# A change to a kernel

A Trainium2 kernel in Tile. Each change is traced through the code before it is run; then its result is given, and at the end why.

## The inputs

From the reference program:

~~~python
D_MODEL = 1024
BATCH = 1
SEQ = 256
DEPTH = 2
HEAD_DIM = 64
ROT_DIM = HEAD_DIM // 4
ROPE_THETA = 500000.0
DIL_GROUPS = ((128, 1), (512, 4), (2048, 16))
HEADS_PER_DIL_GROUP = 2
N_HEADS_A = len(DIL_GROUPS) * HEADS_PER_DIL_GROUP
N_HEADS_B = 6
N_HEADS_M = 4
MOBA_BLOCK = 256
MOBA_TOPK = 3
MOBA_Q_CHUNK = 32
N_MEM = 256
D_FF = 4 * D_MODEL
N_BRANCH = 3
WIDTH_A = N_HEADS_A * HEAD_DIM
WIDTH_A_OUT = HEADS_PER_DIL_GROUP * HEAD_DIM
WIDTH_B = N_HEADS_B * HEAD_DIM
WIDTH_M = N_HEADS_M * HEAD_DIM
D_IN = 3 * WIDTH_A + 3 * WIDTH_B + WIDTH_M + N_BRANCH * D_MODEL
RMS_EPS = 1e-6
NEG_INF = -1e30
DEPTH_2 = 1
GRID_W = 64
CTX_LEN = 256
MLA_HEADS = 8
QK_NOPE = 128
QK_ROPE = 64
V_DIM = 128
Q_LORA = 384
KV_LORA = 256
ROPE_BASE = 10000.0
ROPE_PAIRS = QK_ROPE // 4
Q_BLOCK = 128
ATTN_SCALE = (QK_NOPE + QK_ROPE) ** -0.5
MLA_WIDTH = MLA_HEADS * V_DIM
ML_HEADS = 4
ML_INNER = 1024
ML_HEAD_DIM = ML_INNER // ML_HEADS
QKV_BLOCK = 4
QKV_NBLK = ML_INNER // QKV_BLOCK
def setup_inputs(seed=0):
    out = dict(first_inputs(seed))
    for name, value in second_inputs(seed + 1).items():
        if name != "x":
            out[name + "_2"] = value
    return out
def setup_inputs(seed=0):
    import zlib
    import numpy as np
    out = dict(_drawn_inputs(seed))
    spreads = {}
    factors = {'norm_mix': 2.823,
     'norm_mem': 8.0,
     'ctx_2': 3.395,
     'b_mod_2': 3.679,
     'norm1_2': 8.0,
     'q_norm_2': 8.0,
     'w_uq_2': 3.277,
     'kv_norm_2': 8.0,
     'conv_b_2': 8.0,
     'w_gate_2': 2.681,
     'ml_norm_2': 47.966,
     'ml_skip_2': 8.0,
     'norm2_2': 8.0,
     'final_norm_2': 7.953}
    for name, (base, spread) in spreads.items():
        noise = np.random.default_rng([zlib.crc32(name.encode()), seed]).standard_normal(out[name].shape)
        drawn = base * np.exp(spread * noise) if base else spread * noise
        out[name] = jnp.asarray(drawn.astype(out[name].dtype))
    for name, factor in factors.items():
        out[name] = (out[name] * factor).astype(out[name].dtype)
    return out
~~~

## The kernel

This version passes the check below. Parts that the changes do not touch are left out, as marked.

~~~python
from contextlib import ExitStack
import numpy as np
import concourse.bass as bass
import concourse.tile as tile
from concourse import mybir
from concourse._compat import with_exitstack
FT = mybir.dt.float32
FR = mybir.dt.float32r
AF = mybir.ActivationFunctionType
OP = mybir.AluOpType
AX = mybir.AxisListType
PSUM = bass.MemoryType.PSUM
NEG = -1e30
EPS = 1e-6
PIECE = 512
WR = 4
WH = 4
FA = 3.0
FM = 2.0
PTB = 1
EW = 12
# ... lines 22 to 29 stand in the diff
    cols, parts = {}, []
    n = 0
    def add(name, a):
        nonlocal n
        a = np.asarray(a, f).reshape(P, -1)
        cols[name] = (n, n + a.shape[1])
        n += a.shape[1]
        parts.append(a)
# ... lines 38 to 40 left out
    dil = np.stack([cau & (q - k <= 128), cau & ((q - k) % 4 == 0), cau & ((q - k) % 16 == 0)], 1)
# ... lines 42 to 44 left out
    C = np.zeros((64, 256), f)
    S = np.zeros((64, 256), f)
    for h, pos in enumerate((np.repeat(np.arange(4, dtype=f), 64), np.tile(np.arange(64, dtype=f), 4))):
        a = (pos[:, None] * inv2).astype(f).T
        for half in range(2):
            r = slice(h * 32 + half * 16, h * 32 + half * 16 + 16)
            C[r] = np.cos(a)
# ... lines 52 to 54 left out
    add("ones", np.ones((P, P)))
    add("C2", np.concatenate([C, C]))
# ... lines 57 to 84 left out
def pair_tiles(w):
    K, N = w.shape
    return np.ascontiguousarray(w.reshape(K // 128, 128, N // 256, 256).transpose(2, 1, 0, 3))
def lay_out(i):
# ... lines 89 to 91 left out
    def act_t(x):
        return np.ascontiguousarray(x.reshape(256, 8, 128).transpose(2, 1, 0))
    o["xT"] = act_t(g["x"][0])
    o["memT"] = act_t(g["mem"][0])
    o["ctxT"] = act_t(g["ctx_2"][0])
    wg = np.zeros((128, 24, 32), f)
    wg[:, :, :16] = g["w_gate_2"][0].reshape(24, 128, 16).transpose(1, 0, 2)
    blk = lambda w: w[0].reshape(8, 128, 4).transpose(1, 0, 2).reshape(128, 32)
    parts = [feat(g["norm_mix"]), feat(g["norm_mem"]), feat(g["norm_mlp"]), feat(g["norm_final"]),
# ... lines 101 to 103 left out
             np.tile(g["b_gate_2"].reshape(1, 16), (128, 1)),
             blk(g["w_qblk_2"]), blk(g["w_kblk_2"]), blk(g["w_vblk_2"]),
             g["w_router_2"][0].reshape(8, 128, 16).transpose(1, 0, 2).reshape(128, 128), wg.reshape(128, -1)]
    o["vecs"] = np.ascontiguousarray(np.concatenate(parts, 1))
    assert o["vecs"].shape[1] == vec_layout()[1]
    o["consts"] = shape_constants()[0]
    w_in = g["w_in"]
    o["w_qkv"] = np.ascontiguousarray(w_in[:, :, :2560].reshape(2, 2, 4, 128, 5, 512).transpose(0, 4, 1, 3, 2, 5))
# ... lines 112 to 118 stand in the diff
    w2 = g["w_in_2"][0]
    kr = w2[:, 640:704]
    o["w_in2"] = pair_tiles(np.concatenate([w2[:, 704:1728], w2[:, 384:640], kr, kr, w2[:, :384], w2[:, 1728:]], 1))
    uq = g["w_uq_2"][0].reshape(384, 8, 192)
    uq = np.concatenate([uq[:, :, :128].reshape(384, 1024), uq[:, :, 128:].reshape(384, 512)], 1)
    o["w_uq"] = np.ascontiguousarray(uq.reshape(3, 128, 3, 512).transpose(2, 1, 0, 3))
    ukv = g["w_ukv_2"][0].reshape(256, 8, 2, 128).transpose(0, 2, 1, 3).reshape(256, 2048)
    o["w_ukv"] = np.ascontiguousarray(ukv.reshape(2, 128, 2, 1024).transpose(2, 1, 0, 3))
    o["w_out2"] = pair_tiles(g["w_out_2"][0])
    o["w_mod"] = np.ascontiguousarray(
        g["w_mod_2"][0].reshape(8, 128, 3, 2048).transpose(2, 0, 1, 3))
    for n in ("gate", "up", "down"):
        o["w_e_" + n] = np.ascontiguousarray(g["w_e_%s_2" % n][0])
    last = g["w_e_down_2"][0, 15].reshape(8, 128, 4, 4, 64)
    o["w_e_last"] = np.ascontiguousarray(last.transpose(3, 1, 0, 2, 4).reshape(4, 128, 2, 1024))
    return o
class Filler:
    def __init__(self):
        self.q = []
    def add(self, gen):
        self.q.append(gen)
        return gen
    def fill(self, us):
        while us > 0 and self.q:
            try:
                us -= next(self.q[0]) or 0.0
            except StopIteration:
                self.q.pop(0)
# ... lines 147 to 161 left out
def drain(gen):
    for _ in gen:
        pass
@with_exitstack
def fused_kernel(ctx: ExitStack, tc: tile.TileContext, I, out):
    nc = tc.nc
    V, A, G, PE = nc.vector, nc.scalar, nc.gpsimd, nc.tensor
    ctx.enter_context(tc.manual_schedule(engines={mybir.EngineType.PE}))
    F = Filler()
    cst = ctx.enter_context(tc.tile_pool(name="cst", bufs=1))
    per = ctx.enter_context(tc.tile_pool(name="per", bufs=1))
    sm = ctx.enter_context(tc.tile_pool(name="sm", bufs=4))
    ws = ctx.enter_context(ExitStack())
    wrp = ctx.enter_context(tc.tile_pool(name="wrp", bufs=WR, reuse_waits="tile"))
# ... lines 176 to 179 left out
    ccols, csplit = shape_constants()[1:]
    vcols, nv = vec_layout()
    nc_all = I["consts"].shape[1]
    cbuf = cst.tile([128, csplit], FT, name="cbuf")
    nvw = vcols["wgt"][0]
    vbuf = cst.tile([128, nvw], FT, name="vbuf")
    xT = per.tile([128, 8, 256], FT, name="xT")
    modT = per.tile([128, 2, 48], FT, name="modT")
    sc1 = per.tile([128, 3, 8], FT, name="sc1")
    mhalf = cst.tile([128, 8], FT, name="mhalf")
    V.memset(mhalf, -0.5)
    b1 = ctx.enter_context(ExitStack())
    b1p = b1.enter_context(tc.tile_pool(name="b1p", bufs=1, side="right"))
    mbuf = b1p.tile([128, nc_all - csplit], FT, name="mbuf")
# ... lines 194 to 196 left out
    def vc(n, j=0, w=1):
        o = vcols[n][0] + j
        return vbuf[:, o:o + w]
    ident = cv("ident")
    ones = cv("ones")
    def mm(o, l, r, st, sp):
        PE.matmul(o, l, r, start=st, stop=sp, skip_group_check=True)
    def acc_tile(nm):
        return accp.tile([128, 512], FT, tag="acc", name=nm)
    def fl_tile(nm):
        return flp.tile([128, 512], FT, tag="fl", name=nm)
    def wk_tile(nm):
        return wk.tile([128, 1024], FT, tag="wk", name=nm)
    def pair(o):
        return o.rearrange("p (m n) -> p m n", m=2)
    def both(row):
        return row[:, None, :].to_broadcast([128, 2, 256])
    def load_w(src):
        K, n = src.shape[1], src.shape[2]
        t = wrp.tile([128, 2048], FT, tag="wr", name="wr")
        v = t[:, :K * n].rearrange("p (k n) -> p k n", k=K)
        nc.sync.dma_start(out=v, in_=src)
        return v
    share = [0.0, 0.0]
    def pieces(v):
        K, n = v.shape[1], v.shape[2]
        step = max(1, PIECE // n)
        for k0 in range(0, K, step):
            k1 = min(K, k0 + step)
            for n0 in range(0, n, PIECE):
                n1 = min(n, n0 + PIECE)
                src = v[:, k0:k1, n0:n1]
                hi = whl.tile([128, PIECE], FR, tag="whi", name="whi")
                lo = whl.tile([128, PIECE], FR, tag="wlo", name="wlo")
                sz = (k1 - k0) * (n1 - n0)
                hv = hi[:, :sz].rearrange("p (k n) -> p k n", k=k1 - k0)
                lv = lo[:, :sz].rearrange("p (k n) -> p k n", k=k1 - k0)
                A.copy(hv, src)
                share[1] += share[0]
                if share[1] >= 1:
                    share[1] -= 1
                    G.tensor_tensor(lv, src, hv.bitcast(FT), op=OP.subtract)
                else:
                    V.tensor_tensor(lv, src, hv.bitcast(FT), op=OP.subtract)
                yield k0, k1, n0, hv, lv
    def three(o, wh, wl, xh, xl, st, sp):
        mm(o, wh, xh, st, False)
        mm(o, wh, xl, False, False)
        mm(o, wl, xh, False, sp)
    def w_stationary(v, xs, o):
        xh, xl = xs
        K, n = v.shape[1], v.shape[2]
        for k0, k1, _, hv, lv in pieces(v):
            for k in range(k0, k1):
                for m in range(n // 128):
                    ms = slice(m * 128, (m + 1) * 128)
                    three(o[:, m * 256:(m + 1) * 256], hv[:, k - k0, ms], lv[:, k - k0, ms], xh[:, k], xl[:, k],
                          k == 0 and m == 0, k == K - 1)
                yield 0.33 * (n // 128)
    def x_stationary(v, xs, os_, ks=None, first=True, last=True):
        xh, xl = xs
        K, n = v.shape[1], v.shape[2]
        koff = ks or 0
        for k0, k1, _, hv, lv in pieces(v):
            for k in range(k0, k1):
                for t in range(2):
                    ts_ = slice(t * 128, (t + 1) * 128)
                    kk = k + koff
                    st, sp = first and k == 0, last and k == K - 1
                    if isinstance(os_, tuple):
                        ov, st = os_[0][:, t * n:(t + 1) * n], st and t == 0
                    else:
                        ov = os_[t]
                    mm(ov, xh[:, kk, ts_], hv[:, k - k0], st, False)
# ... lines 271 to 276 stand in the diff
            V.tensor_tensor(lo, src, hi.bitcast(FT), op=OP.subtract)
        else:
            A.activation(hi, src, AF.Copy, scale=scale)
            V.scalar_tensor_tensor(lo, src, scale, hi.bitcast(FT), op0=OP.mult, op1=OP.subtract)
    def square_sum(xv, K, ssum, tp):
        for k in range(K):
            if k == 0:
                A.square(ssum, xv[:, 0])
# ... lines 285 to 301 stand in the diff
    nv0 = vcols["bg"][0]
    kmT = [b1p.tile([128, 2, 256], FT, name=f"kmT{l}") for l in range(2)]
# ... lines 304 to 343 stand in the diff
                stat["rc"] = rstd_cols(ssum, 1024, "mix")
            elif c == 1:
                stat["rb"] = lp.tile([128, 256], FT, tag="rb", name="rb", bufs=2)
                bcast_rows(stat["rc"], stat["rb"])
        zq = [ap.tile([128, 1792], FT, tag="zq", name=f"zq{t}", bufs=2) for t in range(2)]
# ... lines 349 to 364 left out
        def qkv(c):
            zt = [(fl_tile if c % 2 == 0 else acc_tile)(f"z{t}") for t in range(2)]
            for half in range(2):
                yield from x_stationary(load_w(I["w_qkv"][l, c, half]), xs, zt, half * 4, half == 0, half == 1)
            stats(c)
            for a, b, kind, d in segs:
# ... lines 371 to 373 left out
                for t in range(2):
                    dst = (zq[t] if kind == "z" else va[:, t])[:, d + s - a:d + e - a]
# ... lines 376 to 379 left out
        def heads_t(b0, nb, q):
# ... lines 381 to 385 left out
            A.activation(qkT[:, b0:b0 + nb], ps[:, :nb * 256].rearrange("p (b n) -> p b n", n=256), AF.Copy,
                         scale=0.125 if q else 1.0)
# ... lines 388 to 392 left out
            V.tensor_tensor(gv, pair(o), both(stat["rb"]), op=OP.mult)
# ... lines 394 to 425 left out
        PT = {}
        def pt_tile(nm):
            PT[nm] = ap.tile([128, 2304], FT, tag="PT", name="PT" + nm, bufs=PTB)
# ... lines 429 to 432 left out
                ps = wk_tile("sc")
# ... lines 434 to 454 left out
                ps = wk_tile("sc")
# ... lines 456 to 475 left out
                ps = wk_tile("sc")
# ... lines 477 to 493 left out
        def pv_dil():
            otile()
            pt = PT["a"].rearrange("p (b n) -> p b n", b=6)
            po = acc_tile("pva")
            for hs in range(2):
                ov = po[hs * 64:hs * 64 + 64]
# ... lines 500 to 504 left out
        def pv_cau():
            pt = PT["b"].rearrange("p (b n) -> p b n", b=6)
            for b in range(3):
                po = acc_tile("pvb")
# ... lines 509 to 514 left out
        def pv_mem():
            pt = PT["m"][:, :2048].rearrange("p (h k n) -> p h k n", h=4, k=2)
            for b in range(2):
                po = acc_tile("pvm")
# ... lines 519 to 524 left out
        for c in range(3):
            drain(qkv(c))
# ... lines 527 to 532 left out
        def second_heads():
            F.need(c4)
            F.fill(2.5)
# ... lines 536 to 538 left out
            F.fill(FA)
# ... lines 540 to 542 left out
        F.fill(2.5)
        pend, post = None, None
        for pre, (S, T), after in units + [(None, (None, None), None)]:
# ... lines 546 to 548 left out
            F.fill(FA)
# ... lines 550 to 554 left out
                post = pend[2]
            pend = (T, p, after)
        F.fill(2.0)
        post()
        F.fill(1e9)
        oh, ol = oT["h"], oT["l"]
# ... lines 561 to 569 stand in the diff
                    for m in range(2):
                        ms = slice(m * 128, (m + 1) * 128)
                        three(po[b][:, m * 256:(m + 1) * 256], hv[:, k - k0, ms], lv[:, k - k0, ms], oh[:, k], ol[:, k],
                              k in (0, 1, 4) and m == 0, k in (0, 3, 5))
            u = [ap.tile([128, 2, 256], FT, tag=f"u{b}", name=f"u{b}") for b in range(3)]
            for b in range(3):
                V.scalar_tensor_tensor(u[b], gat[:, b * 8 + 2 * mp_:b * 8 + 2 * mp_ + 2], 1.0, pair(po[b]),
                                       op0=OP.add, op1=OP.mult)
            G.tensor_tensor(u[0], u[0], u[1], op=OP.add)
            V.tensor_tensor(u[0], u[0], u[2], op=OP.add)
# ... lines 580 to 650 stand in the diff
        o = vcols["c"][0]
        cc = vbuf[:, o:o + 16].rearrange("p (v k) -> p v k", v=2)
        A.activation(th, cc, AF.Tanh, scale=0.5)
        V.scalar_tensor_tensor(cs, th, 1.0, cc, op0=OP.add, op1=OP.mult)
        st = b1p.tile([128, 8, 32], FT, name="cst8")
        V.memset(st, 0.0)
        V.tensor_scalar(st[:, :, 0:2], cs.rearrange("p v k -> p k v"), 0.5, None, op0=OP.mult)
        for r in range(3):
            o = fl_tile("mod")
            for k in range(8):
                w = load_w(I["w_mod"][r, k][:, None, :])
                for g in range(4):
                    mm(o[32 * g:32 * g + 32, :], st[:, k], w[:, 0, g * 512:(g + 1) * 512], k == 0, k == 7)
                yield 0.9
            s = b1p.tile([128, 512], FT, tag="modr", name="modr", bufs=1)
            A.copy(s, o)
            yield 0.0
            ps = fl_tile("modt")
            for b in range(4):
                PE.transpose(ps[:, b * 128:(b + 1) * 128], s[:, b * 128:(b + 1) * 128], ident)
            pv = ps.rearrange("p (b g x) -> p g b x", b=4, g=4)
            for v in range(2):
                V.tensor_tensor(modT[:, v, r * 16:(r + 1) * 16].rearrange("p (g b) -> p g b", g=4), pv[:, :, :, v],
                                vc("b_mod", r * 16, 16).rearrange("p (g b) -> p g b", g=4), op=OP.add)
            yield 0.3
# ... lines 676 to 689 stand in the diff
    lb_ps = fl_tile("lb0")
    for k in range(8):
        mm(lb_ps[:, 0:16], sh2[:, k:k + 1].to_broadcast([128, 128]), vc("wrt", k * 16, 16), k == 0, k == 7)
    V.tensor_copy(lb0, lb_ps[:, 0:16])
    def pool(st, nm, side="left"):
        return st.enter_context(tc.tile_pool(name=nm, bufs=1, side=side, reuse_waits="tile"))
    rot = [(i + 16) % 32 for i in range(32)]
    def rope2(src, dsts, tp):
        r = tp.tile([128, 256], FT, tag="rp0", name="rp0", bufs=2)
        V.stream_shuffle(r, src, rot)
        V.tensor_tensor(r, r, cv("S2"), op=OP.mult)
        u = tp.tile([128, 256], FT, tag="rp1", name="rp1", bufs=2)
# ... lines 702 to 724 stand in the diff
        kvh = tp.tile([128, 2, 256], FR, tag="kvh", name="kvh")
        kvl = tp.tile([128, 2, 256], FR, tag="kvl", name="kvl")
        for k in range(2):
            split_x(o[:, k * 256:(k + 1) * 256], kvh[:, k], kvl[:, k], vc("kvn", k))
        ss = tp.tile([128, 256], FT, tag="ssum", name="sskv", bufs=2)
        square_sum(pair(o), 2, ss, tp)
        yield None
        if s == 0:
            o = fl_tile("p5")
            yield from w_stationary(load_w(I["w_in2"][5][:, :, 0:128]), xs, o)
            A.copy(kpe, o[:, 0:256])
        wkk = load_w(I["w_ukv"][0])
        rkb = tp.tile([128, 256], FT, tag="rb", name="rkb", bufs=2)
        for mp_ in range(2):
            os_ = []
            for m in (2 * mp_, 2 * mp_ + 1):
                o = fl_tile("kn")
                yield from w_stationary(wkk[:, :, m * 256:(m + 1) * 256], (kvh, kvl), o)
                os_.append(o)
                if m == 0:
                    rkv = rstd_cols(ss, 256, "kv")
                elif m == 1:
                    bcast_rows(rkv, rkb)
            for i in range(2):
                m = 2 * mp_ + i
                V.tensor_tensor(kn[:, 2 * m:2 * m + 2], pair(os_[i]), both(rkb), op=OP.mult)
            yield None
        wvv = load_w(I["w_ukv"][1])
        for n in range(2):
            os_ = [fl_tile(f"v{t}") for t in range(2)]
# ... lines 755 to 766 left out
        ss = tp.tile([128, 256], FT, tag="ssum", name="ssq", bufs=2)
# ... lines 768 to 773 left out
            t = tp.tile([128, 256], FT, tag="sq", name="sq", bufs=2)
# ... lines 775 to 777 left out
        rqb = tp.tile([128, 256], FT, tag="rb", name="rqb", bufs=2)
# ... lines 779 to 799 left out
    def ml_features(xs, xc, qT, kT, ktm, vex, gc, tp):
# ... lines 801 to 821 left out
        def products(f):
            res = []
            for i, n in enumerate(("wv4", "wq4", "wk4")):
# ... lines 825 to 833 left out
                keep = (None, qT, kT)[i]
# ... lines 835 to 841 left out
        def spread(f, res):
# ... lines 843 to 855 left out
            A.activation(ktm[:, :, f * 128:(f + 2) * 128], ps[:, 512:1024].rearrange("p (t n) -> p t n", t=2), AF.Copy,
                         scale=0.0625)
        prev = None
        for f in (0, 2, 4, 6):
            cur = products(f)
# ... lines 861 to 864 left out
            prev = cur
# ... lines 866 to 871 left out
        ps = acc_tile("gtm")
# ... lines 873 to 882 left out
        A.activation(lf, lf, AF.Exp, scale=-1.0)
        A.activation(lf, lf, AF.Ln, bias=1.0)
        V.tensor_scalar(mn, fv, 0.0, None, op0=OP.min)
        V.tensor_tensor(lf, mn, lf, op=OP.subtract)
        yield 0.3
        yield None
        ps = acc_tile("cum")
# ... lines 890 to 897 left out
    def mlstm(qT, kT, hm, tp):
# ... lines 899 to 921 left out
        for d in range(2):
            m0 = tp.tile([128, 4], FT, name=f"m0{d}")
            V.memset(m0, 0.0)
            mprev.append(m0)
        for st in range(4):
            for d in range(2):
                s, t = order[d][st]
                sl = slice(4 * d, 4 * d + 4)
                e = ce[:, st, d]
                mp = mprev[d]
# ... lines 932 to 937 left out
                if st < 3:
                    ml = tp.tile([128, 4], FT, tag="mlast", name="mlast", bufs=2)
# ... lines 940 to 949 left out
        F.fill(FS[0])
        def states(h, C):
            for st in (1, 2):
                for d in range(2):
                    ps = wk_tile("cst")
                    for s_ in ((0, 1) if st == 1 else (2,)):
                        s, t = order[d][s_]
                        vw = tp.tile([128, 257], FT, tag="vw", name="vw", bufs=3)
                        A.activation(vw, vex[s][:, t, h], AF.Copy, scale=ce[:, s_, d, h:h + 1])
                        for dt_ in range(2):
                            mm(ps[:, dt_ * 512:dt_ * 512 + 257],
                               ktm[s][:, t, h * 256 + dt_ * 128:h * 256 + dt_ * 128 + 128], vw, s_ != 1, s_ != 0)
                    pv = ps.rearrange("p (a n) -> p a n", a=2)[:, :, 0:257]
                    nw = tp.tile([128, 2, 257], FT, tag="C", name="C", bufs=6)
                    if st == 1:
                        A.copy(nw, pv)
                    else:
                        V.scalar_tensor_tensor(nw, C[d][0], ce[:, 2, d, 4 + h:5 + h], pv, op0=OP.mult, op1=OP.add)
                    C[d].append(nw)
                    yield
        def scores(h, t, C):
            ts_ = slice(t * 128, (t + 1) * 128)
            ps = acc_tile("S")
            for dt_ in range(2):
                mm(ps[:, 0:128], qT[:, 2 * h + dt_, ts_], kT[:, 2 * h + dt_, ts_], dt_ == 0, dt_ == 1)
            it = wk_tile("inter")
            di = sm.tile([128, 2], FT, tag="di", name="di")
            rr = sm.tile([128, 2], FT, tag="rr", name="rr")
            c_ = sm.tile([128, 2], FT, tag="c_", name="c_")
            sw = []
# ... lines 980 to 985 stand in the diff
                x = tp.tile([128, 128], FT, tag=f"sw{d}", name="sw", bufs=2)
# ... lines 987 to 994 stand in the diff
                    i1 = tp.tile([128, 256], FT, tag="i1", name="i1", bufs=1)
                    A.copy(i1, o[:, 0:256])
                V.scalar_tensor_tensor(di[:, d:d + 1], o[:, 256:257], e[:, 8 + h:9 + h], di[:, d:d + 1], op0=OP.mult,
                                       op1=OP.add)
            V.scalar_tensor_tensor(di, di, -1.0, di, op0=OP.mult, op1=OP.max)
            for d in range(2):
                e = ce[:, sts[d], d]
                V.tensor_tensor(di[:, d:d + 1], di[:, d:d + 1], e[:, 12 + h:13 + h], op=OP.max)
            V.reciprocal(rr, di)
            for d in range(2):
                e = ce[:, sts[d], d]
# ... lines 1006 to 1008 left out
            V.tensor_scalar(hv, hv, c_[:, 0:1], None, op0=OP.mult)
            V.scalar_tensor_tensor(hv, i1, c_[:, 1:2], hv, op0=OP.mult, op1=OP.add)
            def turn():
# ... lines 1012 to 1014 left out
                def last():
                    mm(ps[:, 256:512], pt, vex[1][:, t, h, 0:256], True, True)
                    V.tensor_tensor(hv, ps[:, 256:512], hv, op=OP.add)
                return last
            return turn
        Cs = [([], []) for _ in range(4)]
        gens = [states(h, Cs[h]) for h in range(4)] + [iter(())]
        for _ in gens[0]:
            F.fill(FS[1])
        turn = None
        for h in range(4):
            for t in range(2):
                nxt = scores(h, t, Cs[h])
                if turn:
                    last = turn()
# ... lines 1030 to 1037 left out
        last = turn()
# ... lines 1039 to 1043 left out
        A.activation(dst, pair(o), AF.Tanh, scale=0.5)
        yield None
    def readout(hm, xc, tzg, m2, tp):
# ... lines 1047 to 1054 left out
        G.tensor_tensor(ss, ss, mhalf, op=OP.pow)
        for h in range(4):
            for t in range(2):
                hv = hm[:, t, h * 256:(h + 1) * 256]
                V.tensor_scalar(hv, hv, ss[:, t * 4 + h:t * 4 + h + 1], None, op0=OP.mult)
        F.fill(7.0)
        for j in range(4):
# ... lines 1062 to 1074 left out
            sl = slice(2 * j, 2 * j + 2)
            V.scalar_tensor_tensor(u, tzg[0][:, sl], 1.0, u, op0=OP.add, op1=OP.mult)
            V.scalar_tensor_tensor(m2[:, sl], tzg[1][:, sl], 1.0, u, op0=OP.add, op1=OP.mult)
    def mla(xs, qn, qp, m2, yh, yl, tga, tp):
        scale = float(192 ** -0.5)
# ... lines 1080 to 1084 left out
        PT = {}
        def unit(j, t):
            ts_ = slice(t * 128, (t + 1) * 128)
            def S():
# ... lines 1089 to 1096 left out
                nm = sm.tile([128, 2], FT, tag="nml", name="nml")
# ... lines 1098 to 1118 left out
        def pv(j):
# ... lines 1120 to 1127 left out
            V.scalar_tensor_tensor(u, tg[j], 1.0, pair(o), op0=OP.add, op1=OP.mult)
            sl = slice(2 * j, 2 * j + 2)
            V.scalar_tensor_tensor(u, m2[:, sl], 0.5, u, op0=OP.mult, op1=OP.add)
            A.activation(yh[:, sl], u, AF.Copy, scale=0.5)
            V.scalar_tensor_tensor(yl[:, sl], u, 0.5, yh[:, sl].bitcast(FT), op0=OP.mult, op1=OP.subtract)
        pend, post = None, None
        for n in range(9):
            S, T = unit(n // 2, n % 2) if n < 8 else (None, None)
            p = S() if S else None
            F.fill(FM)
            if post is not None:
# ... lines 1139 to 1145 left out
        F.fill(2.0)
# ... lines 1147 to 1149 left out
    kn = [bp.tile([128, 8, 256], FT, name="kn0"), None]
    vt = [bp.tile([128, 2, 1024], FT, name="vt0"), None]
    kpe = [bp.tile([128, 256], FT, name="kpe0"), None]
    x2p = pool(b2, "x2p")
    ch = x2p.tile([128, 8, 256], FR, tag="xc", name="ch")
    cl = x2p.tile([128, 8, 256], FR, tag="hm", name="cl")
# ... lines 1156 to 1165 stand in the diff
    xs = (hh, hl)
    mlx = ctx.enter_context(ExitStack())
    mlx2 = ctx.enter_context(ExitStack())
    mx_ = pool(mlx2, "mlx")
    ktm = [mx_.tile([128, 2, 1024], FT, name=f"ktm{s}") for s in range(2)]
    vex = [mx_.tile([128, 2, 4, 257], FT, name=f"vex{s}") for s in range(2)]
    gc = [mx_.tile([128, 4, 2, 8], FT, name=f"gc{s}") for s in range(2)]
    with ExitStack() as es:
        fp = pool(es, "b2c")
        xcc = fp.tile([128, 8, 256], FT, name="xcc")
        def ctx_path():
            yield from in_turn(ml_features((ch, cl), xcc, None, None, ktm[0], vex[0], gc[0], fp),
# ... lines 1178 to 1193 stand in the diff
    yst = ctx.enter_context(ExitStack())
    yp = pool(yst, "yp", "right")
    tzg = [yp.tile([128, 8, 256], FT, tag=n, name="t" + n) for n in ("yh", "yl")]
    with ExitStack() as es:
        qp_ = pool(es, "b2q")
        qT = qp_.tile([128, 8, 256], FT, name="qT")
        kT = qp_.tile([128, 8, 256], FT, name="kT")
        share[0] = SH2
        gates = [tanh_pair(7 + 8 * i + j, xs, tzg[i][:, 2 * j:2 * j + 2]) for j in range(4) for i in range(2)]
        with ExitStack() as e2:
            mlf = ml_features(xs, xc, qT, kT, ktm[1], vex[1], gc[1], pool(e2, "b2f"))
            drain(in_turn(mlf, (c for g in gates[:NG] for c in g)))
        share[0] = SH3
        for g in gates[NG:]:
            F.add(g)
        F.fill(2.0)
        with ExitStack() as e2:
            mlstm(qT, kT, hm, pool(e2, "b2m"))
        F.fill(1e9)
# ... lines 1213 to 1220 left out
    with ExitStack() as es:
        tp = pool(es, "b2k")
        g1 = F.add(keys_values(1, xs, kn[1], vt[1], kpe[1], tp))
# ... lines 1224 to 1226 left out
    yh = yp.tile([128, 8, 256], FR, tag="yh", name="y2h")
    yl = yp.tile([128, 8, 256], FR, tag="yl", name="y2l")
    with ExitStack() as es:
        mla(xs, qn, qp, m2, yh, yl, x2p.tile([128, 8, 256], FT, tag="xc", name="tga"), pool(es, "b2l"))
# ... lines 1231 to 1237 left out
    def load_e(upto):
        while nxt[0] < min(upto, len(order_e)):
# ... lines 1240 to 1243 left out
                t = wrp.tile([128, 2048], FT, tag="wr", name="wr").rearrange("p (k n) -> p k n", k=2)
            if (e, n) == (15, "down"):
                src = I["w_e_last"][q]
            else:
                src = I["w_e_" + n][e, q * 256:(q + 1) * 256].rearrange("(k p) f -> p k f", p=128)
# ... lines 1249 to 1253 left out
    rt = ctx.enter_context(tc.tile_pool(name="rt", bufs=1, side="right", reuse_waits="tile"))
# ... lines 1255 to 1262 left out
    def token_side(j):
# ... lines 1264 to 1268 left out
        if j > 1:
            a, b = (0, 768) if j == 2 else (768, 1024)
            for t in range(2):
                sq = scr[:, t * 768:(t + 1) * 768]
# ... lines 1273 to 1278 left out
    for j in range(4):
        o = fl_tile("wo2")
        drain(w_stationary(wo2[j], (yh, yl), o))
# ... lines 1282 to 1289 left out
    rc = rt.tile([128, 2], FT, name="rc2")
# ... lines 1291 to 1301 left out
    nm = rt.tile([128, 2], FT, name="rnm")
    den = rt.tile([128, 2], FT, name="rden")
    aff = rt.tile([128, 2, 16], FT, name="aff")
    V.tensor_reduce(nm, lb, axis=AX.X, op=OP.max, negate=True)
# ... lines 1306 to 1310 left out
    hth = yp.tile([128, 2, 1024], FR, tag="yh", name="hth")
    htl = yp.tile([128, 2, 1024], FR, tag="yl", name="htl")
    for t in range(2):
        fv = scr[:, 2048 + t * 1024:2048 + (t + 1) * 1024]
        A.activation(fv, xtok[t], AF.Copy, scale=rc[:, t:t + 1])
# ... lines 1316 to 1325 left out
    ps = acc_tile("affT")
# ... lines 1327 to 1330 left out
    with tc.tile_pool(name="tk", bufs=1, reuse_waits="tile") as tp:
# ... lines 1332 to 1341 left out
        pre = tp.tile([16, 256], FT, name="prev")
        one = tp.tile([16, 256], FT, name="onev")
        need = tp.tile([16, 1], FT, name="need")
        V.memset(one, 1.0)
        V.tensor_scalar(eq, aT, th, None, op0=OP.is_equal)
        V.scalar_tensor_tensor(gt, aT, th, one, op0=OP.is_gt, op1=OP.mult, accum_out=need)
        V.tensor_tensor_scan(pre, one, eq, 0.0, op0=OP.mult, op1=OP.add)
        V.tensor_scalar(need, need, -1.0, 32.0, op0=OP.mult, op1=OP.add)
        V.scalar_tensor_tensor(eq, pre, need, eq, op0=OP.is_le, op1=OP.mult)
        V.tensor_tensor(gt, gt, eq, op=OP.add)
        V.tensor_tensor_scan(pre, one, gt, 0.0, op0=OP.mult, op1=OP.add)
        V.tensor_tensor(pre, pre, gt, op=OP.mult)
        ps = acc_tile("slot")
# ... lines 1355 to 1364 left out
            o = (fl_tile if d % 2 else acc_tile)("xs")
# ... lines 1366 to 1405 left out
    for e in range(16):
# ... lines 1407 to 1438 left out
        for q in range(4):
# ... lines 1440 to 1447 left out
            ps_ = slice((q % 2) * 64, (q % 2) * 64 + 64)
# ... lines 1449 to 1451 left out
            if q == 1:
                for k in (0, 2, 4, 6):
# ... lines 1454 to 1456 left out
                    else:
                        sq = mo.tile([128, 256], FT, tag="sq", name="sq", bufs=2)
                        A.square(sq, xT[:, k])
                        G.tensor_tensor(sse, sse, sq, op=OP.add)
            if q == 2:
# ... lines 1462 to 1464 left out
                fin = w[:, 0:2]
# ... lines 1466 to 1471 left out
    for k in (1, 3, 5, 7):
        residual(k)
        sq = mo.tile([128, 256], FT, tag="sqo", name="sq", bufs=4)
        A.square(sq, xT[:, k])
        sqs.append(sq)
    G.tensor_tensor(sqs[0], sqs[0], sqs[1], op=OP.add)
    V.tensor_tensor(sqs[2], sqs[2], sqs[3], op=OP.add)
# ... lines 1479 to 1514 left out
~~~

## The check

Each version is built for the chip and then run in the instruction-level simulator with its race detector on. The run must end, and the outputs must be finite and agree with the reference within bounds. A version can fail by a data race, a semaphore race, a deadlock, NaN or inf, wrong values, a read of memory that it has not written, or a refusal by the build. The simulator fills memory that was never written with NaN and refuses most reads of bytes that still belong to an earlier tile. Tile gives a tile its slot at its first write; tiles of one tag take their slots in the order in which the code first writes them, while other ready work may be reordered; a deadlock over slots is found when the kernel is built.

## Change 1, to the kernel above

~~~diff
--- before.py
+++ after.py
@@ -22,8 +22,9 @@
 SH1 = 0.34
 SH2 = 0.34
 SH3 = 0.25
-NG = 3
-FS = (4.0, 0.4, 1.0, 1.0)
+NG = 1
+FX = (8.0, 5.0, 10.0)
+FS = (2.0, 0.4, 0.4, 0.8)
 def shape_constants():
     f = np.float32
     P = 128
@@ -112,7 +113,7 @@
     o["w_gates"] = np.stack([pair_tiles(w_in[l, :, 2560:]) for l in range(2)])
     o["w_prj"] = np.stack([pair_tiles(np.concatenate([g["w_proj_a"][l], g["w_proj_b"][l], g["w_proj_m"][l]]))
                            for l in range(2)])
-    o["w_out"] = np.stack([pair_tiles(g["w_out"][l]) for l in range(2)])
+    o["w_out"] = np.ascontiguousarray(g["w_out"].reshape(2, 4, 2, 128, 1024).transpose(0, 1, 3, 2, 4))
     o["w_mkv"] = np.stack([pair_tiles(g["w_mem_kv"][l]) for l in range(2)])
     o["w_up"] = np.stack([pair_tiles(g["w_up"][l]) for l in range(2)])
     o["w_down"] = np.ascontiguousarray(g["w_down"].reshape(2, 16, 2, 128, 1024).transpose(0, 1, 3, 2, 4))
@@ -271,6 +272,25 @@
                     mm(ov, xh[:, kk, ts_], lv[:, k - k0], False, False)
                     mm(ov, xl[:, kk, ts_], hv[:, k - k0], False, sp)
                 yield 1.3 * n / 512
+    def out_banks():
+        dw = [wk_tile(f"dn{j}") for j in range(2)]
+        return [dw[j // 2][:, (j % 2) * 512:(j % 2) * 512 + 512] for j in range(4)]
+    def accumulate(w, dn, xh, xl, kx, first, last):
+        def one(k, m, hv, lv, m0, kk):
+            ms = slice((m - m0) * 128, (m - m0 + 1) * 128)
+            three(dn[m // 2][:, (m % 2) * 256:(m % 2) * 256 + 256], hv[:, kk, ms], lv[:, kk, ms], xh[:, kx + k],
+                  xl[:, kx + k], first and k == 0 and m % 2 == 0, last and k == 1)
+        if last:
+            for q in range(4):
+                for k0, k1, _, hv, lv in pieces(w[:, :, q * 256:(q + 1) * 256]):
+                    for m in (2 * q, 2 * q + 1):
+                        for k in range(k0, k1):
+                            one(k, m, hv, lv, 2 * q, k - k0)
+        else:
+            for k0, k1, n0, hv, lv in pieces(w):
+                for k in range(k0, k1):
+                    for m in range(n0 // 128, n0 // 128 + hv.shape[2] // 128):
+                        one(k, m, hv, lv, n0 // 128, k - k0)
     def split_x(src, hi, lo, scale=None):
         if scale is None:
             A.copy(hi, src)
@@ -285,17 +305,17 @@
             else:
                 t = tp.tile([128, 256], FT, tag="sq", name="sq", bufs=2)
                 A.square(t, xv[:, k])
-                V.tensor_tensor(ssum, ssum, t, op=OP.add)
-    def rstd_cols(ssum, n, nm):
-        ps = acc_tile("ps_" + nm)
+                G.tensor_tensor(ssum, ssum, t, op=OP.add)
+    def rstd_cols(ssum, n, nm, bank=None):
+        ps = (bank or acc_tile)("ps_" + nm)
         for t in range(2):
             mm(ps[:, t:t + 1], ssum[:, t * 128:(t + 1) * 128], ones[:, 0:1], t == 0, True)
         r = sm.tile([128, 2], FT, tag="rc_" + nm, name="rc_" + nm, bufs=2)
         V.tensor_scalar(r, ps[:, 0:2], 1.0 / n, EPS, op0=OP.mult, op1=OP.add)
         G.tensor_tensor(r, r, mhalf[:, 0:2], op=OP.pow)
         return r
-    def bcast_rows(col2, dst):
-        ps = acc_tile("ps_bc")
+    def bcast_rows(col2, dst, bank=None):
+        ps = (bank or acc_tile)("ps_bc")
         for t in range(2):
             mm(ps[:, t * 128:(t + 1) * 128], col2[:, t:t + 1].to_broadcast([128, 128]), ident, t == 0, True)
         V.tensor_copy(dst, ps[:, 0:256])
@@ -304,40 +324,69 @@
     vm = [b1p.tile([128, 2, 256], FT, name=f"vm{l}") for l in range(2)]
     with tc.tile_pool(name="memp", bufs=1) as mp:
         memT = mp.tile([128, 8, 256], FT, name="memT")
-        nc.sync.dma_start(out=vbuf[:, :nv0], in_=I["vecs"][:, :nv0])
-        nc.sync.dma_start(out=memT, in_=I["memT"])
-        wkm = load_w(I["w_mkv"][0, 0])
-        nc.scalar.dma_start(out=cbuf, in_=I["consts"][:, :csplit])
-        rc = None
-        for l in range(2):
+        nc.scalar.dma_start(out=vbuf[:, :nv0], in_=I["vecs"][:, :nv0])
+        wkm = wrp.tile([128, 2048], FT, tag="wr", name="wr").rearrange("p (k n) -> p k n", k=8)
+        for k in range(0, 8, 2):
+            nc.sync.dma_start(out=memT[:, k:k + 2], in_=I["memT"][:, k:k + 2])
+            nc.sync.dma_start(out=wkm[:, k:k + 2], in_=I["w_mkv"][0, 0][:, k:k + 2])
+        nc.sync.dma_start(out=cbuf, in_=I["consts"][:, :csplit])
+        def mem_side(l, o, w):
             mh = mp.tile([128, 8, 256], FR, tag="mh", name="mh")
             ml = mp.tile([128, 8, 256], FR, tag="ml", name="ml")
-            for k in range(8):
-                split_x(memT[:, k], mh[:, k], ml[:, k], vc("g_mem", l * 8 + k))
-            o = fl_tile("kmem")
-            drain(w_stationary(wkm if l == 0 else load_w(I["w_mkv"][l, 0]), (mh, ml), o))
-            o2 = fl_tile("vmem")
-            drain(x_stationary(load_w(I["w_mkv"][l, 1]), (mh, ml), (o2,)))
-            if rc is None:
-                ssum = mp.tile([128, 256], FT, name="mssum")
-                square_sum(memT, 8, ssum, mp)
-                rc = rstd_cols(ssum, 1024, "mem")
-                rb = mp.tile([128, 256], FT, name="mrb")
-                bcast_rows(rc, rb)
-                nc.sync.dma_start(out=xT, in_=I["xT"])
-                nc.scalar.dma_start(out=vbuf[:, nv0:nvw], in_=I["vecs"][:, nv0:nvw])
-                nc.scalar.dma_start(out=mbuf, in_=I["consts"][:, csplit:])
-            V.tensor_tensor(kmT[l], pair(o), both(rb), op=OP.mult)
-            for t in range(2):
-                A.activation(vm[l][:, t], o2[:, t * 256:(t + 1) * 256], AF.Copy, scale=rc[:, t:t + 1])
-    def layer(l, lp, ap):
-        hh = lp.tile([128, 8, 256], FR, tag="hh", name="hh")
-        hl = lp.tile([128, 8, 256], FR, tag="hl", name="hl")
+            g = w_stationary(w, (mh, ml), o)
+            for k in range(0, 8, 2):
+                for i in (k, k + 1):
+                    split_x(memT[:, i], mh[:, i], ml[:, i], vc("g_mem", l * 8 + i))
+                next(g)
+                next(g)
+            drain(g)
+            return mh, ml
+        def values(l, xs, o):
+            drain(x_stationary(load_w(I["w_mkv"][l, 1]), xs, (o,)))
+        def keep(l, ok, ov):
+            if ok is not None:
+                V.tensor_tensor(kmT[l], pair(ok), both(rb), op=OP.mult)
+            if ov is not None:
+                for t in range(2):
+                    A.activation(vm[l][:, t], ov[:, t * 256:(t + 1) * 256], AF.Copy, scale=rc[:, t:t + 1])
+        ok = fl_tile("kmem")
+        xs = mem_side(0, ok, wkm)
+        ssum = mp.tile([128, 256], FT, name="mssum")
+        square_sum(memT, 8, ssum, mp)
+        ov = fl_tile("vmem")
+        values(0, xs, ov)
+        nc.sync.dma_start(out=xT, in_=I["xT"])
+        nc.scalar.dma_start(out=vbuf[:, nv0:nvw], in_=I["vecs"][:, nv0:nvw])
+        nc.scalar.dma_start(out=mbuf, in_=I["consts"][:, csplit:])
+        rc = rstd_cols(ssum, 1024, "mem")
+        ok1 = acc_tile("kmem")
+        xs = mem_side(1, ok1, load_w(I["w_mkv"][1, 0]))
+        rb = mp.tile([128, 256], FT, name="mrb")
+        bcast_rows(rc, rb)
+        keep(0, ok, ov)
+        ov = fl_tile("vmem")
+        values(1, xs, ov)
+        keep(1, ok1, ov)
+    def updated(dn):
+        for j in range(4):
+            if dn:
+                V.tensor_tensor(xT[:, 2 * j:2 * j + 2], xT[:, 2 * j:2 * j + 2], pair(dn[j]), op=OP.add)
+            yield 2 * j
+            yield 2 * j + 1
+    def split_and_sum(dn, g0, tp):
+        hh = tp.tile([128, 8, 256], FR, tag="hh", name="hh")
+        hl = tp.tile([128, 8, 256], FR, tag="hl", name="hl")
+        ssum = tp.tile([128, 256], FT, tag="ssum", name="ssum", bufs=2)
+        for k in updated(dn):
+            split_x(xT[:, k], hh[:, k], hl[:, k], vc(g0[0], g0[1] + k))
+            sq = ssum if k == 0 else tp.tile([128, 256], FT, tag="sq", name="sq", bufs=2)
+            A.square(sq, xT[:, k])
+            if k:
+                G.tensor_tensor(ssum, ssum, sq, op=OP.add)
+        return hh, hl, ssum
+    def layer(l, lp, ap, dn):
+        hh, hl, ssum = split_and_sum(dn, ("g_mix", l * 8), lp)
         xs = (hh, hl)
-        for k in range(8):
-            split_x(xT[:, k], hh[:, k], hl[:, k], vc("g_mix", l * 8 + k))
-        ssum = lp.tile([128, 256], FT, tag="ssum", name="ssum", bufs=2)
-        square_sum(xT, 8, ssum, lp)
         stat = {}
         def stats(c):
             if c == 0:
@@ -561,9 +610,12 @@
         yh = lp.tile([128, 8, 256], FR, tag="hh", name="yh")
         yl = lp.tile([128, 8, 256], FR, tag="hl", name="yl")
         branch = (0, 1, 1, 1, 2, 2)
-        for mp_ in range(4):
-            pw = wk_tile("prj")
-            po = [pw[:, 0:512], pw[:, 512:1024], acc_tile("prjm")]
+        nb = [0]
+        def project(mp_):
+            po = []
+            for _ in range(3):
+                po.append((fl_tile, acc_tile)[nb[0] % 2]("prj"))
+                nb[0] += 1
             for k0, k1, _, hv, lv in pieces(load_w(I["w_prj"][l, mp_])):
                 for k in range(k0, k1):
                     b = branch[k]
@@ -580,71 +632,46 @@
             sl = slice(2 * mp_, 2 * mp_ + 2)
             A.activation(yh[:, sl], u[0], AF.Copy, scale=0.5)
             V.scalar_tensor_tensor(yl[:, sl], u[0], 0.5, yh[:, sl].bitcast(FT), op0=OP.mult, op1=OP.subtract)
+        dn = out_banks()
         for mp_ in range(4):
-            o = fl_tile("wo")
-            drain(w_stationary(load_w(I["w_out"][l, mp_]), (yh, yl), o))
-            sl = slice(2 * mp_, 2 * mp_ + 2)
-            V.tensor_tensor(xT[:, sl], xT[:, sl], pair(o), op=OP.add)
-    def mlp(l, mp, side):
-        hh = mp.tile([128, 8, 256], FR, tag="hh", name="hh")
-        hl = mp.tile([128, 8, 256], FR, tag="hl", name="hl")
-        for k in range(8):
-            split_x(xT[:, k], hh[:, k], hl[:, k], vc("g_mlp", l * 8 + k))
-        ssum = mp.tile([128, 256], FT, tag="ssum", name="ssum", bufs=2)
-        square_sum(xT, 8, ssum, mp)
+            project(mp_)
+            if mp_:
+                accumulate(load_w(I["w_out"][l, mp_ - 1]), dn, yh, yl, 2 * mp_ - 2, mp_ == 1, False)
+        accumulate(load_w(I["w_out"][l, 3]), dn, yh, yl, 6, False, True)
+        return dn
+    def mlp(l, mp, side, dn):
+        hh, hl, ssum = split_and_sum(dn, ("g_mlp", l * 8), mp)
         rb = mp.tile([128, 256], FT, tag="rb", name="rb", bufs=2)
-        r2 = sm.tile([128, 2], FT, tag="r2", name="r2")
-        def stats(c):
-            if c == 1:
-                rc = rstd_cols(ssum, 1024, "mlp")
-                V.tensor_tensor(r2, rc, rc, op=OP.mult)
-            elif c == 2:
-                bcast_rows(r2, rb)
-        dw = [wk_tile(f"dn{j}") for j in range(2)]
-        dn = [dw[j // 2][:, (j % 2) * 512:(j % 2) * 512 + 512] for j in range(4)]
+        dn = out_banks()
         def up(c):
             o = acc_tile("up")
-            drain(w_stationary(load_w(I["w_up"][l, c]), (hh, hl), o))
-            r = mp.tile([128, 512], FT, tag="ur", name="ur", bufs=2)
-            A.activation(r, o, AF.Relu)
-            u = mp.tile([128, 512], FT, tag="uu", name="uu", bufs=2)
-            V.tensor_tensor(u, r, r, op=OP.mult)
+            return o, w_stationary(load_w(I["w_up"][l, c]), (hh, hl), o)
+        def relu2(o):
+            r = mp.tile([128, 2, 256], FT, tag="ur", name="ur", bufs=2)
+            V.scalar_tensor_tensor(r, pair(o), 0.0, both(rb), op0=OP.max, op1=OP.mult)
+            A.square(r, r)
             uh = mp.tile([128, 2, 256], FR, tag="uh", name="uh", bufs=2)
             ul = mp.tile([128, 2, 256], FR, tag="ul", name="ul", bufs=2)
-            split_x(pair(u), uh, ul)
+            split_x(r, uh, ul)
             return uh, ul
-        def down(c, us):
-            uh, ul = us
-            w = load_w(I["w_down"][l, c])
-            last = c == 15
-            def one(k, m, hv, lv, m0, kk):
-                ms = slice((m - m0) * 128, (m - m0 + 1) * 128)
-                three(dn[m // 2][:, (m % 2) * 256:(m % 2) * 256 + 256], hv[:, kk, ms], lv[:, kk, ms], uh[:, k],
-                      ul[:, k], c == 0 and k == 0 and m % 2 == 0, last and k == 1)
-            if last:
-                for q in range(4):
-                    for k0, k1, _, hv, lv in pieces(w[:, :, q * 256:(q + 1) * 256]):
-                        for m in (2 * q, 2 * q + 1):
-                            for k in range(k0, k1):
-                                one(k, m, hv, lv, 2 * q, k - k0)
-            else:
-                for k0, k1, n0, hv, lv in pieces(w):
-                    for k in range(k0, k1):
-                        for m in range(n0 // 128, n0 // 128 + hv.shape[2] // 128):
-                            one(k, m, hv, lv, n0 // 128, k - k0)
-        prev = up(0)
+        o, g = up(0)
+        drain(g)
+        rc = rstd_cols(ssum, 1024, "mlp", fl_tile)
         for c in range(1, 16):
-            cur = up(c)
-            down(c - 1, prev)
-            stats(c)
+            o2, g = up(c)
+            if c == 1:
+                next(g)
+                next(g)
+                bcast_rows(rc, rb, fl_tile)
+                prev = relu2(o)
+            drain(g)
+            cur = relu2(o2)
+            accumulate(load_w(I["w_down"][l, c - 1]), dn, *prev, 0, c == 1, False)
             prev = cur
             for _ in range(side[1]):
                 next(side[0], None)
-        down(15, prev)
-        for j in range(4):
-            t = mp.tile([128, 2, 256], FT, tag="rs", name="rs", bufs=2)
-            V.tensor_tensor(t, pair(dn[j]), both(rb), op=OP.mult)
-            V.tensor_tensor(xT[:, 2 * j:2 * j + 2], xT[:, 2 * j:2 * j + 2], t, op=OP.add)
+        accumulate(load_w(I["w_down"][l, 15]), dn, *prev, 0, False, True)
+        return dn
     def modulation():
         cs = per.tile([128, 2, 8], FT, name="cs")
         th = per.tile([128, 2, 8], FT, name="cth")
@@ -676,14 +703,15 @@
         for j, (v, s, n) in enumerate(((0, 8, "n1"), (1, 8, "n1"), (0, 32, "n2"))):
             V.scalar_tensor_tensor(sc1[:, j], modT[:, v, s:s + 8], 1.0, vc(n, 0, 8), op0=OP.add, op1=OP.mult)
     mod = modulation()
+    dn = None
     for l in range(2):
         with ExitStack() as es:
             lp = es.enter_context(tc.tile_pool(name=f"lp{l}", bufs=1, reuse_waits="tile"))
             ap = es.enter_context(tc.tile_pool(name=f"ap{l}", bufs=1, reuse_waits="tile"))
-            layer(l, lp, ap)
+            dn = layer(l, lp, ap, dn)
         if l == 0:
             with tc.tile_pool(name="mp0", bufs=1, reuse_waits="tile") as mp:
-                mlp(l, mp, (mod, 2))
+                dn = mlp(l, mp, (mod, 2), dn)
     drain(mod)
     sh2 = modT[:, 0, 24:32]
     lb0 = per.tile([128, 16], FT, name="lb0")
@@ -702,23 +730,17 @@
         G.tensor_tensor(u, src, cv("C2"), op=OP.mult)
         for sl, d in dsts:
             V.tensor_tensor(d, u[sl], r[sl], op=OP.add)
-    def modulated(src, rb, j, sh, tp, emit):
+    def modulated(src, rb, sc, sh, tp, emit, eng=None):
         for k in range(8):
             t = tp.tile([128, 256], FT, tag="modt", name="modt", bufs=2)
-            V.scalar_tensor_tensor(t, src[:, k], sc1[:, j, k:k + 1], rb, op0=OP.mult, op1=OP.mult)
+            (eng or V).scalar_tensor_tensor(t, src[:, k], sc[:, k:k + 1], rb, op0=OP.mult, op1=OP.mult)
             emit(k, t, sh[:, k:k + 1])
+            yield
     def into(hh, hl):
         def emit(k, t, shc):
             A.activation(hh[:, k], t, AF.Identity, bias=shc)
             V.scalar_tensor_tensor(hl[:, k], t, shc, hh[:, k].bitcast(FT), op0=OP.add, op1=OP.subtract)
         return emit
-    def row_stats(src, K, n, nm, tp):
-        ssum = tp.tile([128, 256], FT, tag="ssum", name="ssum", bufs=2)
-        square_sum(src, K, ssum, tp)
-        rb = tp.tile([128, 256], FT, tag="rb", name="rb", bufs=2)
-        def stats():
-            bcast_rows(rstd_cols(ssum, n, nm), rb)
-        return rb, stats
     def keys_values(s, xs, kn, vt, kpe, tp):
         o = fl_tile("kvl")
         yield from w_stationary(load_w(I["w_in2"][4]), xs, o)
@@ -980,6 +1002,10 @@
             hv = hm[:, t, h * 256:(h + 1) * 256]
             sts = [2 if order[d][2] == (1, t) else 3 for d in range(2)]
             for d in range(2):
+                for dt_ in range(2):
+                    mm(it[:, d * 512:d * 512 + 257], qT[:, 2 * h + dt_, ts_], C[d][sts[d] - 2][:, dt_], dt_ == 0,
+                       dt_ == 1)
+            for d in range(2):
                 e = ce[:, sts[d], d]
                 W = tp.tile([128, 128], FT, tag="W", name="W", bufs=2)
                 A.activation(W, am[t][:, 4 * d + h], AF.Exp, bias=nMt[:, d, t, h:h + 1])
@@ -987,8 +1013,6 @@
                 V.scalar_tensor_tensor(x, ps[:, 0:128], 0.0625, W, op0=OP.mult, op1=OP.mult, accum_out=di[:, d:d + 1])
                 sw.append(x)
                 o = it[:, d * 512:d * 512 + 257]
-                for dt_ in range(2):
-                    mm(o, qT[:, 2 * h + dt_, ts_], C[d][sts[d] - 2][:, dt_], dt_ == 0, dt_ == 1)
                 if d == 0:
                     A.copy(hv, o[:, 0:256])
                 else:
@@ -1156,10 +1180,18 @@
     with tc.tile_pool(name="mp1", bufs=1, reuse_waits="tile") as mp:
         src = mp.tile([128, 8, 256], FT, name="ctxT")
         nc.sync.dma_start(out=src, in_=I["ctxT"])
-        rbc, st_c = row_stats(src, 8, 1024, "in", mp)
-        st_c()
-        modulated(src, rbc, 1, modT[:, 1, 0:8], mp, into(ch, cl))
-        mlp(1, mp, (iter(()), 0))
+        def context():
+            yield
+            ssum = mp.tile([128, 256], FT, name="ssc")
+            square_sum(src, 8, ssum, mp)
+            yield
+            yield
+            rcc = rstd_cols(ssum, 1024, "in", fl_tile)
+            yield
+            rbc = mp.tile([128, 256], FT, name="rbc")
+            bcast_rows(rcc, rbc, fl_tile)
+            yield from modulated(src, rbc, sc1[:, 1], modT[:, 1, 0:8], mp, into(ch, cl))
+        dn = mlp(1, mp, (context(), 1), dn)
     b1.close()
     hh = x2p.tile([128, 8, 256], FR, tag="hh", name="hh")
     hl = x2p.tile([128, 8, 256], FR, tag="hl", name="hl")
@@ -1178,16 +1210,36 @@
                                keys_values(0, (ch, cl), kn[0], vt[0], kpe[0], fp))
         share[0] = SH1
         cg = F.add(ctx_path())
-        F.fill(2.0)
-        rb, st1 = row_stats(xT, 8, 1024, "fin", fp)
-        F.fill(8.0)
-        st1()
+        s1 = fp.tile([128, 256], FT, name="s1")
+        s2 = fp.tile([128, 256], FT, name="s2")
+        for k in updated(dn):
+            for s_, sc, eng in ((s1, 1.0, G), (s2, vc("g_fin", k), V)):
+                d = s_ if k == 0 else fp.tile([128, 256], FT, tag="sqf", name="sq", bufs=3)
+                A.activation(d, xT[:, k], AF.Square, scale=sc)
+                if k:
+                    eng.tensor_tensor(s_, s_, d, op=OP.add)
+        scg = fp.tile([128, 8], FT, name="scg")
+        V.tensor_tensor(scg, sc1[:, 0], vc("g_fin", 0, 8), op=OP.mult)
+        F.fill(FX[0])
+        r1 = rstd_cols(s1, 1024, "fin")
+        ps = acc_tile("ps_s2")
+        for t in range(2):
+            mm(ps[:, t:t + 1], s2[:, t * 128:(t + 1) * 128], ones[:, 0:1], t == 0, True)
+        r2 = fp.tile([128, 2], FT, name="r2")
+        V.scalar_tensor_tensor(r2, ps[:, 0:2], 1.0 / 1024, r1, op0=OP.mult, op1=OP.mult)
+        V.tensor_tensor(r2, r2, r1, op=OP.mult)
+        V.tensor_scalar(r2, r2, EPS, None, op0=OP.add)
+        G.tensor_tensor(r2, r2, mhalf[:, 0:2], op=OP.pow)
+        V.tensor_tensor(r2, r2, r1, op=OP.mult)
+        F.fill(FX[1])
+        rb2 = fp.tile([128, 256], FT, name="rb2")
+        bcast_rows(r2, rb2)
+        rb1 = fp.tile([128, 256], FT, name="rb1")
+        bcast_rows(r1, rb1)
+        drain(modulated(xT, rb2, scg, modT[:, 0, 0:8], fp, into(hh, hl)))
+        F.fill(FX[2])
         for k in range(8):
-            V.scalar_tensor_tensor(xT[:, k], xT[:, k], vc("g_fin", k), rb, op0=OP.mult, op1=OP.mult)
-        rb, st2 = row_stats(xT, 8, 1024, "in", fp)
-        F.fill(10.0)
-        st2()
-        modulated(xT, rb, 0, modT[:, 0, 0:8], fp, into(hh, hl))
+            G.scalar_tensor_tensor(xT[:, k], xT[:, k], vc("g_fin", k), rb1, op0=OP.mult, op1=OP.mult)
         F.need(cg)
     xc = x2p.tile([128, 8, 256], FT, tag="xc", name="xc")
     hm = x2p.tile([128, 2, 1024], FT, tag="hm", name="hm")
~~~

### Trace

1. The diff, hunk by hunk.
- Constants: `NG`, `FX`, `FS`.
- `w_out` gets layout (2, 4, 128, 2, 1024).
- New `out_banks` (both halves of two `wk` tiles) and `accumulate`.
- `square_sum` adds on GpSimd. `rstd_cols` and `bcast_rows` gain `bank`.
- Memory prologue: sliced DMAs, `mem_side`/`values`/`keep`, tags fl, acc, mh, ml.
- `updated`, `split_and_sum`; `layer` and `mlp` take and return `dn`.
- `project` uses fl/acc in turn. `w_out` goes through `accumulate`.
- `mlp`: `rb` is applied before the square.
- `modulated` becomes a generator; `row_stats` is removed.
- `scores`: the `it` matmuls move up.
- Context work becomes a side generator. The final norm is fused through s1, s2, r1, r2.

2. Prologue matmuls. `wkm` is [128,8,256], so `pieces` uses step 512//256 = 2. `w_stationary` yields once per k. Trip k=0 splits memT 0 and 1, then two `next(g)` run k=0 and 1. Trip k=6 splits 6 and 7 and runs the same. Does any matmul read an unwritten mh slice? None does; the pair is always split first. The DMAs write slices k:k+2 for k=0,2,4,6, all eight, and `memT` matches.

3. Prologue banks. The two fl tiles are kmem and vmem of layer 0. acc carries ps_mem, then kmem of layer 1, then ps_bc. The bufs of these pools are left out; with two of each, ps_bc needs ps_mem's slot, which `V.tensor_scalar(r, ps[:, 0:2]` frees. `keep(0, ok, ov)` precedes the next vmem's first write. mh with one slot: `values(0, xs, ov)` comes before `mem_side(1, ...)`, so the old readers are already in PE order. `rb` and `rc` are closures that are bound before `keep` is called.

4. GpSimd sums. `G.tensor_tensor(ssum, ssum, t)` takes SBUF operands only, including the call with `pair(o)`, where the ScalarE square does the PSUM read. The Trainium skill forbids Pool only PSUM operands (PSUM page), so the operand placement is legal. Tile gives the waits between Pool instructions.

5. `accumulate` for w_out. Chunk c holds rows 256c + 128k + p, and the operand is `xh[:, kx + k]` with kx = 2c: project indices 0, 2, 4, then 6. For w [128,2,1024], step is 1 and n0 is 0 or 512; m runs 0..3 then 4..7. Start is set only at c=0, k=0, m even. m=0 clears its whole bank, m=1 then finds clear bits and overwrites, k=1 adds. That matches the `has_written` rule on the skill's PSUM page. In the last branch, n=256 gives a piece of both k, m in 2q and 2q+1, columns 0 and 128. dn[m//2] half m%2 is output tile m, and `pair(dn[j])` goes to xT 2j, 2j+1. Correct.

6. `project` banks. Trip 0 takes fl, acc, fl; trip 1 acc, fl, acc; trip 2 fl, acc, fl. Can PE wait on itself? A third tile of a tag waits for VectorE's read of trip mp_-1, whose inputs are matmuls already ahead on PE. The reads take `gat` and `po` as inputs. yh slices 2mp_:2mp_+2 are written before the chunk that reads them. No cycle.

7. Lifetime of dn. Layer 0 leaves both wk tiles full; `split_and_sum` reads all four banks in `updated` before `mlp` writes new ones. New dn is first written in trip c=1, after `up(0)`, which itself needs the updated xT. After `mlp(0)` layer 1 reads dn before its own `wk_tile("sc")`. `drain(mod)` and lb0 use fl only. After `mlp(1)`, `F.add(ctx_path())` emits nothing; `updated(dn)` runs before the first `F.fill`. Every update reaches xT once.

8. `split_and_sum`: for dn None, `updated` still yields 0..7. For k=0 `sq` is ssum itself, later ones are added. hh, hl, ssum are complete on return, and `stats` finds ssum.

9. `mlp` loop. acc: o(0), o2(1); the third, at c=2, needs o(0), which `relu2(o)` read at c=1. uh with bufs=2: relu2(0), relu2(1), then relu2(2) after accumulate(0) was issued. At c=15 cur is chunk 15, accumulate takes 14, then 15 closes. rb is written at c=1 before the first relu2. Values: (max(o,0)·r)² equals the old relu²·r², applied per token before the down product; the token axis commutes. The STT has one PSUM input, legal.

10. Side generators. mod has 3·10 = 30 yields; 15·2 calls reach the last, so no fl tile stays open across layer 1. rstd and bcast take fl before mod's first call. For context: calls 1 to 4 give nothing, sums, nothing, rstd; call 5 bcast and k=0; calls 6 to 12 k=1..7. Fifteen calls are made, so ch and cl are whole. The src DMA and `sc1[:, 1]` precede.

11. Final norm. s1 = Σx², s2 = Σ(gx)². r1 = rstd(s1). r2 = ((s2/1024)·r1·r1 + EPS)^-0.5 · r1. modulated gives x·(sc·g)·r2, which equals the old two steps. The rescale of xT by g·r1 comes after `drain(modulated(...))`, so hh and hl see unscaled x. The ps_s2 second column, start False, falls on a cleared bit and overwrites. r1 holds its own tag until the broadcasts.

12. Is `G.scalar_tensor_tensor` accepted? Its operands are SBUF fp32 with a pointer scalar. The Trainium skill does not say whether Pool has this op; it only excludes PSUM. This stays a small risk of refusal. New callers of `modulated`: both printed ones drain it. Callers in left-out lines cannot be checked.

13. acc use between fills. rstd, ps_s2 and the broadcasts each release before the next is needed, so they get by with one free acc slot. Whether ctx_path holds both acc tiles at 8 or 13 µs depends on left-out lines of `products`. The gtm and cum reads follow their writes closely.

14. `scores`. Both d matmul pairs need C[d][0 or 1], built by `states` already, and write separate 512-column banks of `it`. They wait on nothing from this call's W. The reads of `o` follow. NG=1 leaves seven gates in F, all run by `F.fill(1e9)` before readout. Slicing `gates[NG:]` covers the rest.

15. Space: b2c gains roughly 7 KiB (s1, s2, three sqf, rb1, rb2); mp1 loses uu and rs and gains ssc and rbc. The totals cannot be formed, but b2c stands without yp and b2q, 32 KiB that later phases carry.

16. Weighing. No certain fault was found. The riskiest new access is dn living across pool and phase borders; `for k in updated(dn)` ahead of any new wk write closes it. Left over are Pool's STT, hidden acc holding, and space. The forecast is a pass.

Verdict before the run: it passes the check (chance of passing: 82 in 100).

### Result

The version was refused by the build.

~~~text
ValueError: I-10282: Engine Pool is invalid for TensorScalarPtr instruction. Must be DVE. A scalar_tensor_tensor runs only on the Vector engine (DVE), and the compiler refuses the program. Use nc.vector.scalar_tensor_tensor
  line 1564, in kernel: fused_kernel(tc, aps, out)
  line 1242, in fused_kernel: G.scalar_tensor_tensor(xT[:, k], xT[:, k], vc("g_fin", k), rb1, op0=OP.mult, op1=OP.mult)
~~~

## Trying a fix

Step 12 named this risk. I-10282 refuses line 1242, `G.scalar_tensor_tensor(xT[:, k], ...)`, because TensorScalarPtr must be on DVE. The loop needs `V`. The `(eng or V)` in `modulated` stays on `V`: no call passes the new `eng`.

~~~diff
--- before.py
+++ after.py
@@ -1240,5 +1240,5 @@
         F.fill(FX[2])
         for k in range(8):
-            G.scalar_tensor_tensor(xT[:, k], xT[:, k], vc("g_fin", k), rb1, op0=OP.mult, op1=OP.mult)
+            V.scalar_tensor_tensor(xT[:, k], xT[:, k], vc("g_fin", k), rb1, op0=OP.mult, op1=OP.mult)
         F.need(cg)
     xc = x2p.tile([128, 8, 256], FT, tag="xc", name="xc")
~~~

The eight rescales take the same operands on an engine that accepts the instruction, and they still follow `drain(modulated(...))`, so `hh` and `hl` read the unscaled `xT`. No tile or byte is added. The refusal came while line 1242 was being traced, so nothing behind it has been tested: slot deadlocks, the space of `b2c` and the accumulator tiles held between fills remain open. The arithmetic and bank order read correctly, which makes a pass likely. Chance of passing: 80 in 100.

The patched version passed the check.

The run confirms the build accepts this version and its outputs agree with the reference in simulation; the patched version was not run on a chip. The patch cures the fault, adds no order beyond the operands' own and a place in the Vector engine's queue, and gives up only the move of the final rescale to GpSimd. The unused `eng` of `modulated` would meet the same refusal if a caller passed `G`. The other hunks passed together, none alone.

## Why change 1 failed

The rule comes from the message: the instruction behind `scalar_tensor_tensor` exists only on the Vector engine, whatever memory its operands are in. `xT`, `vbuf` and `rb1` are all SBUF float32, so the operands are not at fault, and the first pass, k=0, is enough to stop the build. Before the change the same kind of rescale was written with `V.scalar_tensor_tensor`, and that engine choice protected it.

On a chip. The build refuses this version, so no program exists and nothing reaches a chip.

The trace in hindsight. Step 12 found the right line and asked the right question, "Is `G.scalar_tensor_tensor` accepted?", then left it open as "a small risk of refusal". It checked memory and dtype, and took a rule that excludes PSUM operands almost as permission for the opcode.

The printed passing kernel gave a strong hint, though no proof: every printed `scalar_tensor_tensor` there is on `V`, while the printed compute lines on `G` carry only `tensor_tensor`, including the `pow` form. A first use of an opcode on an engine deserved more weight than a footnote.

Step 16 then named the lifetime of `dn` as the riskiest access. Step 4 settles only `G.tensor_tensor` and lends nothing to the other opcode. A recount of step 10 holds: 3·10 = 30 yields against 15·2 calls, and twelve of fifteen calls issue all of the writes of `context`. Step 12 also says that both printed callers of `modulated` drain it; only the final norm calls `drain`, while `context` delegates with `yield from`, and it is the call count of step 10 that shows it runs to its last write. The other risks that step 16 left open, hidden acc holding and space, did not stop the patched version.

To carry over. When a change moves an instruction from `V` to `G`, check the opcode itself for that engine, apart from its operands and memory: `scalar_tensor_tensor` is refused on Pool even with all operands in SBUF, while the `tensor_tensor` calls of this kernel are accepted there.
